# A change to a kernel

A Trainium2 kernel in Tile. Each change is traced through the code before it is run; then its result is given, and at the end why.

## The inputs

From the reference program:

~~~python
D_MODEL = 1024
BATCH = 1
SEQ = 256
DEPTH = 1
HEAD_DIM = 64
GRID_W = 64
NA_HEADS = 8
NA_WIN_ROWS = 8
NA_WIN_COLS = 16
NA_QCOL_BLOCK = 16
NA_KCOL_BLOCK = NA_QCOL_BLOCK + NA_WIN_COLS
DIL_CONFIGS = ((128, 1), (512, 4), (2048, 16))
DIL_HEADS_PER_GROUP = 4
DIL_N_GROUPS = len(DIL_CONFIGS)
DIL_QBLOCK = 64
ROT_DIM = HEAD_DIM // 4
ROPE_THETA = 500000.0
NA_WIDTH = NA_HEADS * HEAD_DIM
DIL_WIDTH = DIL_N_GROUPS * DIL_HEADS_PER_GROUP * HEAD_DIM
DIL_OUT_WIDTH = DIL_HEADS_PER_GROUP * HEAD_DIM
IN_WIDTH = 3 * NA_WIDTH + 3 * DIL_WIDTH + 2 * D_MODEL
PEER_HEADS = 8
PEER_NKEYS = 128
PEER_NEXPERTS = PEER_NKEYS * PEER_NKEYS
PEER_QDIM = 256
PEER_TOPK = 16
PEER_CHUNK = 256
PLE_DIM = 256
RMS_EPS = 1e-6
CHUNK = 64
Q_BLOCK = 128
MIX_WIDTH = D_MODEL
POOL_WIDTH = MIX_WIDTH // 2
POOL_WINDOWS = (2, 4, 8, 16)
POOL_GROUPS = len(POOL_WINDOWS)
POOL_GROUP_DIM = POOL_WIDTH // POOL_GROUPS
ATTN_WIDTH = MIX_WIDTH - POOL_WIDTH
DIFF_HEAD_DIM = 64
D_FF = 2816
EPS = 1e-6
def setup_inputs(seed=0):
    out = dict(first_inputs(seed))
    for name, value in second_inputs(seed + 1).items():
        if name != "x":
            out[name + "_2"] = value
    return out
def setup_inputs(seed=0):
    import zlib
    import numpy as np
    out = dict(_drawn_inputs(seed))
    spreads = {}
    factors = {'qk_norm_na': 3.072,
     'qk_norm_dil': 3.832,
     'norm_ple': 5.058,
     'lambda_q1_2': 2.919,
     'conv_b_2': 5.147,
     'pool_scale_2': 2.752,
     'attn_norm_g_2': 3.005,
     'norm_ffn_g_2': 3.534}
    for name, (base, spread) in spreads.items():
        noise = np.random.default_rng([zlib.crc32(name.encode()), seed]).standard_normal(out[name].shape)
        drawn = base * np.exp(spread * noise) if base else spread * noise
        out[name] = jnp.asarray(drawn.astype(out[name].dtype))
    for name, factor in factors.items():
        out[name] = (out[name] * factor).astype(out[name].dtype)
    return out
~~~

## The kernel

This version passes the check below. Parts that the changes do not touch are left out, as marked.

~~~python
from contextlib import ExitStack, contextmanager
import numpy as np
import concourse.bass as bass
import concourse.tile as tile
from concourse import mybir
from concourse._compat import with_exitstack
F32 = mybir.dt.float32
F32R = mybir.dt.float32r
F16 = mybir.dt.float16
BF = mybir.dt.bfloat16
I32 = mybir.dt.int32
U32 = mybir.dt.uint32
AF = mybir.ActivationFunctionType
OP = mybir.AluOpType
AX = mybir.AxisListType
PSUM = bass.MemoryType.PSUM
P = 128
S = 256
D = 1024
KD = D // P
EPS = 1e-6
NEG = -1.0e30
NKEY = 128
TOPK = 16
NROUTE = 48
NFIRST = 112
TAIL = 2
LJ = 1
TPLE = 3
TMIX = 3
RP = 2
PA = 2
PB = 2
PC = 0
PD = 1
PE_ = 2
PF = 1
# ... lines 38 to 41 left out
DP = 1
ROWAT = 1
DSQ = ((0, 0),)
EARLY = 4
HOOK = 3
ROW2 = 2
KORDER = (0, 2, 1, 3, 4, 6, 5, 7)
WARM = 8
QSTEP = 2
USTEP = 1
STEPS = (2, 1, 2)
WIDTH = (3, 6)
MIX_ORDER = (4, 5, 6, 0, 1, 2, 3, 7)
GSCALE = 16384.0
NPAIR = 22
G_MIX, G_FFN, G_PLE, G_MIX2, G_FFN2 = 0, 8, 16, 24, 32
QK_NA, QK_DIL, P_SCALE, A_GAIN, CONV_W, CONV_B = 40, 42, 44, 48, 52, 184
N_SMALL = 228
C_ID, C_BONE, C_INVF = 0, 128, 256
N_CONST = 257
ROW = [TOPK // (r + 1) for r in range(TOPK)]
OFF = [sum(ROW[:r]) for r in range(TOPK)]
NCAND = sum(ROW)
class HL:
    def __init__(self, hi, lo):
        self.hi, self.lo = hi, lo
    def __getitem__(self, i):
        return HL(self.hi[i], self.lo[i])
class Stream:
    def __init__(self, ctx, tc, nc, units, raw_bufs=4, part_bufs=3):
        self.tc, self.nc, self.units = tc, nc, units
        self.raw_bufs, self.ahead = raw_bufs, part_bufs - 1
        self.raw_pool = ctx.enter_context(tc.tile_pool(name="wraw", bufs=raw_bufs))
        self.part_pools = [ctx.enter_context(tc.tile_pool(name="wpart", bufs=part_bufs))]
        self.raw, self.part = {}, {}
        self.product = None
        self.loaded = self.split_to = self.used = 0
    def extend(self, ctx, bufs):
        self.part_pools.append(ctx.enter_context(self.tc.tile_pool(name="wpart2", bufs=bufs)))
        self.ahead += bufs
    def pieces(self, i, w):
        return [slice(0, w)] if i else [slice(0, w // 2), slice(w // 2, w)]
    def load(self, n):
        while self.loaded < min(n, len(self.units)):
            src = self.units[self.loaded]
            w = src.shape[1]
            r = self.raw_pool.tile([P, 1024], F32, name="wr", tag="wr")
            for c in self.pieces(self.loaded, w):
                self.nc.sync.dma_start(r[:, c], src[:, c])
            self.raw[self.loaded] = (r, w)
            self.loaded += 1
    def split(self, n):
        while self.split_to < min(n, len(self.units)):
            i = self.split_to
            self.load(i + 1)
            r, w = self.raw.pop(i)
            pool = self.part_pools[i % len(self.part_pools)]
            hi = pool.tile([P, 1024], F32R, name="wh", tag="wh")
            lo = pool.tile([P, 1024], F32R, name="wl", tag="wl")
            for c in self.pieces(i, w):
                self.last = [self.nc.scalar.activation(hi[:, c], r[:, c], AF.Copy).ins,
                             self.nc.vector.tensor_tensor(lo[:, c], r[:, c], hi[:, c].bitcast(F32), op=OP.subtract).ins]
            self.part[i] = HL(hi, lo)
            self.split_to += 1
            self.load(self.split_to + self.raw_bufs)
    @contextmanager
    def first(self):
        with ExitStack() as order:
            for e in self.last + ([] if self.product is None else [self.product]):
                order.enter_context(self.tc.issue_after(e))
            yield
    def get(self, ahead=None):
        i = self.used
        self.split(i + 1 + (self.ahead if ahead is None else ahead))
        self.used += 1
        return self.part.pop(i)
class Background:
    def __init__(self, stream):
        self.stream = stream
        self.jobs = []
        self.width = 1
    def add(self, gen):
        self.jobs.append(gen)
    def step(self, n=1):
        for _ in range(n):
            done = []
            for job in self.jobs[:self.width]:
                try:
                    with self.stream.first():
                        next(job)
                except StopIteration:
                    done.append(job)
            self.jobs = [j for j in self.jobs if j not in done]
    def drain(self):
        while self.jobs:
            self.step()
class Order:
    def __init__(self, tc, nc):
        self.tc, self.nc = tc, nc
        self.engines = [e.engine for e in (nc.tensor, nc.vector, nc.scalar)]
        self.start = self.stop = None
        self.last = {}
    def edge(self, after, before):
        info = mybir.DependencyInfo(mybir.DependencyClass.NoSync, mybir.DependencyReason.DATA)
        self.tc.add_manual_dep(after, before.name, info, reason="order")
    def in_turn(self, ins):
        for i, j in zip(ins, ins[1:]):
            self.edge(j.ins, i.ins)
    def begin(self):
        self.close()
        self.start, self.last = len(self.nc.cur_bb.bb.instructions), {}
    def end(self):
        if self.start is None:
            return
        for i in self.nc.cur_bb.bb.instructions[self.start:]:
            if i.engine in self.engines:
                if i.engine in self.last:
                    self.edge(i, self.last[i.engine])
                self.last[i.engine] = i
        self.start, self.stop = None, len(self.nc.cur_bb.bb.instructions)
    def close(self):
        if self.stop is None:
            return
        for i in self.nc.cur_bb.bb.instructions[self.stop:]:
            if i.engine in self.last and i.engine in self.engines[1:]:
                self.edge(i, self.last[i.engine])
        self.stop = None
def pause(n):
    for _ in range(n):
        yield
def run(gen):
    for _ in gen:
        pass
@with_exitstack
def block_kernel(ctx, tc, nc, a, out, dbg=None):
    TT, TS, STT, ACT = nc.vector.tensor_tensor, nc.vector.tensor_scalar, nc.vector.scalar_tensor_tensor, nc.scalar.activation
    MM = nc.tensor.matmul
    def debug(name, ap):
        if dbg is not None and name in dbg:
            nc.sync.dma_start(dbg[name], ap)
    cst = ctx.enter_context(tc.tile_pool(name="cst", bufs=1))
    keep = ctx.enter_context(tc.tile_pool(name="keep", bufs=1))
    pmm = ctx.enter_context(tc.tile_pool(name="pmm", bufs=2, space=PSUM))
    ptr = ctx.enter_context(tc.tile_pool(name="ptr", bufs=2, space=PSUM))
    def even(pool, shape, name, dtype=F32, bufs=None):
        t = pool.tile([P, 512 // (4 if dtype in (F32, U32) else 2)], dtype, name=name, **({} if bufs is None else {"bufs": bufs}))
        n = int(np.prod(shape))
        v = t[:, :n]
        if len(shape) > 1:
            v = v.rearrange("p (a b) -> p a b", a=shape[0])
        return v
    x = keep.tile([P, 2, D], F32, name="x")
    def load_x(n):
        for t in range(2):
            c = slice(n * 512, (n + 1) * 512)
            nc.sync.dma_start(x[:, t, c], a["x"][t][:, c])
    ident = cst.tile([P, P], F32, name="ident")
    nc.scalar.dma_start(ident, a["con"][:, :P])
    load_x(0)
    small = cst.tile([P, N_SMALL], F32, name="small")
    nc.scalar.dma_start(small, a["small"])
    nc.scalar.preload_act_table_set("natural_log_exp_and_others")
    eps = cst.tile([P, 1], F32, name="eps")
    nc.vector.memset(eps, EPS)
    ones = cst.tile([P, P], F32, name="ones")
    nc.vector.memset(ones, 1.0)
    p = ptr.tile([P, P], F32, name="warm", tag="mm")
    for i in range(WARM):
        nc.tensor.matmul(p, lhsT=ones, rhs=ones, start=True, stop=True)
    mhalf = cst.tile([P, 2], F32, name="mhalf")
    nc.vector.memset(mhalf, -0.5)
    identb = cst.tile([P, P], BF, name="identb")
    nc.vector.tensor_copy(identb, ident)
    sums = cst.tile([P, 8], F32, name="sums")
    cst.tile([P, 32], F32, name="room")
# ... lines 217 to 234 left out
    for g in range(NPAIR):
        units += [a["w_up"][g], a["w_up"][NPAIR + g]]
        if g > 2:
            units.append(a["w_down"][g - 3])
    units += [a["w_down"][g] for g in range(NPAIR - 3, NPAIR)]
    st = Stream(ctx, tc, nc, units, raw_bufs=4, part_bufs=3)
    st.load(1)
    load_x(1)
    st.load(4)
    bg = Background(st)
    order = Order(tc, nc)
    hT = HL(keep.tile([P, KD, S], F32R, name="h_hi"), keep.tile([P, KD, S], F32R, name="h_lo"))
    def mm3(o, l, r, start, stop):
        MM(o, lhsT=l.hi, rhs=r.hi, start=start, stop=False)
        MM(o, lhsT=l.hi, rhs=r.lo, start=False, stop=False)
        st.product = MM(o, lhsT=l.lo, rhs=r.hi, start=False, stop=stop).ins
    def split(dst, src):
        ins = ACT(dst.hi, src, AF.Copy)
        TT(dst.lo, src, dst.hi.bitcast(F32), op=OP.subtract)
        return ins
    def even_odd(ap):
        return ap.rearrange("p (t n) -> p n t", t=2)
    def in_order(ap):
        return ap.rearrange("p (n t) -> p n t", t=2)
    def rms_rstd(pool, small_pool=None):
        if small_pool is not None or isinstance(pool, type):
            own = small_pool or pool
            ss, rstd = own.tile([P, 2, 2], F32, name="ss"), own.tile([P, 2], F32, name="rstd")
        else:
            ss, rstd = even(pool, (2, 2), "ss"), even(pool, (2,), "rstd")
        for n in range(2):
            for t in range(2):
                junk = pool.tile([P, 512], BF, name=f"junk{int((n, t) in DSQ)}", bufs=1)
                c = slice(n * 512, (n + 1) * 512)
                if (n, t) in DSQ:
                    STT(junk, x[:, t, c], 1.0 / D, x[:, t, c], op0=OP.mult, op1=OP.mult, accum_out=ss[:, n, t:t + 1])
                else:
                    ACT(junk, x[:, t, c], AF.Square, scale=1.0 / 32, accum_out=ss[:, n, t:t + 1])
        STT(ss[:, 0, :], ss[:, 0, :], EPS, ss[:, 1, :], op0=OP.add, op1=OP.add)
        order.end()
        nc.gpsimd.tensor_tensor(rstd, ss[:, 0, :], mhalf, op=OP.pow)
        return rstd
    class Norm:
        def __init__(self, g0, ordered=False, second=None):
            self.g0, self.ordered, self.tiles, self.second = g0, ordered, {}, second
        def transposes(self, t, n):
            for k2 in (2 * n, 2 * n + 1):
                if k2 not in self.tiles:
                    if self.second is None and k2 >= 2:
                        p = pacc.tile([P, 512], F32, name=f"acc{2 * (k2 - 2)}")
                    else:
                        p = (ptr if k2 < 2 else self.second).tile([P, 512], F32, name="tr", tag="mm")
                    self.tiles[k2] = p.rearrange("p (j s) -> p j s", j=2)
                for j in range(2):
                    k = 2 * k2 + j
                    nc.tensor.transpose(self.tiles[k2][:, j, t * P:(t + 1) * P], x[:, t, k * P:(k + 1) * P], ident)
        def evacuate(self, n, part=slice(0, 4)):
            for k in KORDER[4 * n:4 * n + 4][part]:
                g = small[:, self.g0 + k:self.g0 + k + 1]
                src, dst = self.tiles[k // 2][:, k % 2, :], hT[:, k, :]
                if self.ordered:
                    src, dst = even_odd(src), HL(in_order(dst.hi), in_order(dst.lo))
                ACT(dst.hi, src, AF.Identity, scale=g)
                STT(dst.lo, src, g, dst.hi.bitcast(F32), op0=OP.mult, op1=OP.subtract)
        def rest(self):
            self.transposes(1, 1)
            self.evacuate(1)
    def token_row(pool, rstd, ordered=False):
        dg = pool.tile([P, 2, P], F32, name="dg", bufs=1)
        for t in range(2):
            TS(dg[:, t, :], ident, rstd[:, t:t + 1], None, op0=OP.mult)
        p = ptr.tile([P, S], F32, name="row", tag="mm")
        MM(p, lhsT=ones, rhs=dg, start=True, stop=True)
        row = pool.tile([P, S], F32, name="row", bufs=1)
        if ordered:
            ACT(in_order(row), even_odd(p), AF.Copy)
        else:
            ACT(row, p, AF.Copy)
        return row
    def rescale(pool, row, dst, bufs=2):
        for k in range(0, KD, 2):
            r = pool.tile([P, 2, S], F32, name="rsc", bufs=bufs)
            TT(r, hT.hi[:, k:k + 2, :].bitcast(F32), hT.lo[:, k:k + 2, :].bitcast(F32), op=OP.add)
            TT(r, r, row[:, None, :].to_broadcast([P, 2, S]), op=OP.mult)
            split(dst[:, k:k + 2, :], r)
            yield
    def feature_unit(o, w, rhs, half=None):
        for i, k in enumerate(KORDER):
            if i == HOOK and half is not None:
                half()
            mm3(o, w[:, k * P:(k + 1) * P], rhs[:, k, :], i == 0, i == KD - 1)
    def new_acc():
        return [pacc.tile([P, 512], F32, name=f"acc{i}") for i in range(4)]
    def token_unit(acc, w, lhs, k, first, last):
        for t in range(2):
            for n in range(2):
                mm3(acc[2 * t + n], lhs[:, k, t * P:(t + 1) * P], w[:, n * 512:(n + 1) * 512], first, last)
    def finish(acc, lhs_k, add, norm=None, tokens_first=False):
        if norm is not None:
            order.begin()
        ws = [st.get(len(lhs_k) - 1 - i) for i in range(len(lhs_k))]
        quarters = [(t, n) for t in range(2) for n in range(2)] if tokens_first else [(t, n) for n in range(2) for t in range(2)]
        for b, (t, n) in enumerate(quarters):
            for i, w in enumerate(ws):
                l, k = lhs_k[i]
                mm3(acc[2 * t + n], l[:, k, t * P:(t + 1) * P], w[:, n * 512:(n + 1) * 512], False, i == len(ws) - 1)
            add(t, n)
            if len(st.part_pools) > 1:
                st.split(st.used + max(1, b))
            elif b in (1, 3):
                st.split(st.used + b // 2 + 1)
            if norm is not None and b:
                if b == 3:
                    norm.evacuate(0, slice(EARLY, 4))
                norm.transposes(*quarters[b - 1])
                if b == 2:
                    norm.evacuate(0, slice(0, EARLY))
    def token_stage(acc, lhs, ks, add, norm, then={}, tail=None):
        tail = tail or TAIL
        for i, k in enumerate(ks[:-tail]):
            token_unit(acc, st.get(0 if i in then and not i else None), lhs, k, i == 0, False)
            if i in then:
                then[i]()
        finish(acc, [(lhs, k) for k in ks[-tail:]], add, norm)
    def add_to_x(acc):
        def add(t, n):
            c = slice(n * 512, (n + 1) * 512)
            TT(x[:, t, c], x[:, t, c], acc[2 * t + n], op=OP.add)
        return add
    with ExitStack() as ph:
        big = ph.enter_context(tc.tile_pool(name="b1", bufs=1))
        norm = Norm(G_MIX, second=ptr)
        for n in range(2):
            for t in range(2):
                if (t, n) != (1, 1):
                    norm.transposes(t, n)
            if n == 0:
                norm.evacuate(0)
        bones = big.tile([P, P], F32R, name="bones")
        rot = big.tile([P, 2, S], F32, name="rot")
        nc.sync.dma_start(rot, a["rot"])
        mask = big.tile([P, 2, 512], BF, name="mask")
        with tc.tile_pool(name="mraw", bufs=1) as nr:
            mraw = nr.tile([P, 1024], F32, name="mraw")
            nc.sync.dma_start(mraw, a["dil_mask"])
            nc.vector.tensor_copy(mask.rearrange("p a b -> p (a b)"), mraw)
            raw = nr.tile([P, P], F32, name="bones_raw")
            nc.sync.dma_start(raw, a["con"][:, C_BONE:C_BONE + P])
            ACT(bones, raw, AF.Copy)
        tiny = ph.enter_context(tc.tile_pool(name="t1", bufs=2))
        tiny.tile([P, 24], F32, name="room")
        wk = ph.enter_context(tc.tile_pool(name="w1", bufs=2))
        qkd = big.tile([P, 2, 6, S], F32, name="qkd")
        qka = big.tile([P, 2, 4, S], F32, name="qka")
        vv = big.tile([P, 2, 1280], F32, name="vv")
        gates = big.tile([P, 16, S], F32, name="gates")
        o_na = HL(big.tile([P, 4, S], F32R, name="ona_h"), big.tile([P, 4, S], F32R, name="ona_l"))
        o_dil = HL(big.tile([P, 2, S], F32R, name="odil_h"), big.tile([P, 2, S], F32R, name="odil_l"))
        banks = ExitStack()
        psc = banks.enter_context(tc.tile_pool(name="psc", bufs=2, space=PSUM))
        def head_norm(raw, sq, dst, g0, rope):
            ss = ptr.tile([P, 2, S], F32, name="tr", tag="mm")
            MM(ss, lhsT=bones, rhs=sq.hi, start=True, stop=False)
            MM(ss, lhsT=bones, rhs=sq.lo, start=False, stop=True)
            yield
            rs = wk.tile([P, 2, S], F32, name="rs")
            ACT(rs, ss, AF.Ln, scale=1.0 / 64, bias=eps)
            ACT(rs, rs, AF.Exp, scale=-0.5)
            qn = wk.tile([P, 2, S], F32, name="qn") if rope else dst
            for w in range(2):
                STT(qn[:, w, :], raw[:, w, :], small[:, g0 + w:g0 + w + 1], rs[:, w, :], op0=OP.mult, op1=OP.mult)
            yield
            if rope:
                r2 = wk.tile([P, 2, S], F32, name="r2")
                nc.vector.stream_shuffle(r2, qn, [i + 8 if i < 8 else i - 8 if i < 16 else i for i in range(32)])
                TT(qn, qn, rot[:, 0:1, :].to_broadcast([P, 2, S]), op=OP.mult)
                TT(r2, r2, rot[:, 1:2, :].to_broadcast([P, 2, S]), op=OP.mult)
                TT(dst, qn, r2, op=OP.add)
        def scores():
            return psc.tile([P, 1024], F32, name="sc")
        def dilated(cj):
            yield from pause(PA)
            both = [scores() for _ in range(2)]
            ins = []
            for qt in range(2):
                for sc in both:
                    ins.append(MM(sc[:, qt * 512:(qt + 1) * 512], lhsT=identb, rhs=mask[:, qt, :], start=True, stop=False))
            for qt in range(2):
                q = slice(qt * P, (qt + 1) * P)
                for g in range(3):
                    for h, sc in enumerate(both):
                        row = slice(64 * h, 64 * h + 64)
                        o = sc[:, qt * 512:(qt + 1) * 512]
                        o, keys = (o[:, :S], slice(0, S)) if g == 0 else (o[:, (g + 1) * P:(g + 2) * P], q)
                        ins.append(MM(o, lhsT=qkd[row, 0, 2 * g + cj, q], rhs=qkd[row, 1, 2 * g + cj, keys], start=False, stop=g == 2))
            order.in_turn(ins)
            yield
            rest = [dilated_rest(2 * cj + h, sc) for h, sc in enumerate(both)]
            for job in rest:
                bg.add(job)
                next(job)
        def dilated_rest(j, sc):
            po, cj = 64 * (j % 2), j // 2
            row = slice(po, po + 64)
            mx = tiny.tile([P, 8], F32, name="mx")
            nc.vector.tensor_reduce(mx[:, 0:2], sc.rearrange("p (a b) -> p a b", a=2), axis=AX.X, op=OP.max)
            TS(mx[:, 2:4], mx[:, 0:2], -0.125, None, op0=OP.mult)
            pr = wk.tile([P, 2, 512], F32, name="pr", tag="pr")
            for qt in range(2):
                ACT(pr[:, qt, :], sc[:, qt * 512:(qt + 1) * 512], AF.Exp, scale=0.125, bias=mx[:, 2 + qt:3 + qt], accum_out=mx[:, 4 + qt:5 + qt])
            nc.vector.reciprocal(mx[:, 6:8], mx[:, 4:6])
            for qt in range(2):
                TS(pr[:, qt, :], pr[:, qt, :], mx[:, 6 + qt:7 + qt], None, op0=OP.mult)
            yield from pause(1 + PB)
            pT = wk.tile([P, 4, S], F32, name="pT", tag="pT")
            for qt in range(2):
                p = ptr.tile([P, 4, P], F32, name="tr", tag="mm")
                for i in range(4):
                    nc.tensor.transpose(p[:, i, :], pr[:, qt, i * P:(i + 1) * P], ident)
                yield
                ACT(pT[:, :, qt * P:(qt + 1) * P], p, AF.Copy)
            yield from pause(PC)
            pv = ptr.tile([P, S], F32, name="pv", tag="mm")
            c = 512 + j * 64
            for kt in range(2):
                MM(pv[row, :], lhsT=vv[:, kt, c:c + 64], rhs=pT[:, kt, :], start=kt == 0, stop=False)
            for g in (1, 2):
                for t in range(2):
                    q = slice(t * P, (t + 1) * P)
                    MM(pv[row, q], lhsT=vv[:, t, c + g * S:c + g * S + 64], rhs=pT[:, g + 1, q], start=False, stop=g == 2 and t == 1)
            yield
            split(HL(o_dil.hi[row, cj, :], o_dil.lo[row, cj, :]), pv[row, :])
        def neighbourhood(hp):
            bias = wk.tile([P, 4, S], F32, name="pr", tag="pr")
            nc.sync.dma_start(bias, a["na_bias"][hp])
            yield
            yield from pause(PD)
            sc = scores()
            ins = []
            for qt in range(2):
                for hh in range(2):
                    i, po = 2 * hh + qt, 64 * hh
                    ins.append(MM(sc[:, i * S:(i + 1) * S], lhsT=qka[po:po + 64, 0, hp, qt * P:(qt + 1) * P],
                                  rhs=qka[po:po + 64, 1, hp, :], start=True, stop=True))
            order.in_turn(ins)
            yield
            pr = bias.rearrange("p a b -> p (a b)")
            STT(pr, sc, 0.125, pr, op0=OP.mult, op1=OP.add)
            mx = tiny.tile([P, 12], F32, name="mxn")
            nc.vector.tensor_reduce(mx[:, 0:4], pr.rearrange("p (a b) -> p a b", a=4), axis=AX.X, op=OP.max, negate=True)
            for i in range(4):
                ACT(pr[:, i * S:(i + 1) * S], pr[:, i * S:(i + 1) * S], AF.Exp, bias=mx[:, i:i + 1], accum_out=mx[:, 4 + i:5 + i])
            nc.vector.reciprocal(mx[:, 8:12], mx[:, 4:8])
            for i in range(4):
                TS(pr[:, i * S:(i + 1) * S], pr[:, i * S:(i + 1) * S], mx[:, 8 + i:9 + i], None, op0=OP.mult)
            yield from pause(1 + PE_)
            pT = wk.tile([P, 2, 2, S], F32, name="pTn", tag="pT")
            for hh in range(2):
                for qt in range(2):
                    p = ptr.tile([P, 2, P], F32, name="trn", tag="mm")
                    for kt in range(2):
                        c = (2 * hh + qt) * S + kt * P
                        nc.tensor.transpose(p[:, kt, :], pr[:, c:c + P], ident)
                    yield
                    ACT(pT[:, hh, :, qt * P:(qt + 1) * P], p, AF.Copy)
            yield from pause(PF)
            pv = ptr.tile([P, S], F32, name="pvn", tag="mm")
            for hh in range(2):
                for kt in range(2):
                    c = (2 * hp + hh) * 64
                    MM(pv[64 * hh:64 * hh + 64, :], lhsT=vv[:, kt, c:c + 64], rhs=pT[:, hh, kt, :], start=kt == 0, stop=kt == 1)
            yield
            neighbourhood.last = split(o_na[:, hp, :], pv)
        hP = mT = HL(big.tile([P, KD, S], F32R, name="hp_h"), big.tile([P, KD, S], F32R, name="hp_l"))
        for i, (c, n) in enumerate(((512, 512), (1024, 256), (0, 512))):
            ps = scores()
            per = 1024 // n
            for kk in range(KD // per):
                w = st.get(None if i or kk else 0)
                for kw in range(per):
                    k, cw = per * kk + kw, slice(kw * n, (kw + 1) * n)
                    for t in range(2):
                        mm3(ps[:, t * 512:t * 512 + n], hT[:, k, t * P:(t + 1) * P], w[:, cw], k == 0, k == 7)
                if i == 0 and kk == 0:
                    norm.rest()
                if i == 0 and kk == 1:
                    rstd = rms_rstd(wk, tiny)
            for t in range(2):
                ACT(vv[:, t, c:c + n], ps[:, t * 512:t * 512 + n], AF.Identity, scale=rstd[:, t:t + 1])
            if i == 0:
                run(rescale(wk, token_row(wk, rstd), hP))
        def heads(raw, sq, dst, g0, rope, jobs):
            yield from head_norm(raw, sq, dst, g0, rope)
            for job in jobs:
                bg.add(job)
        bg.width = WIDTH[0]
        late = ()
        for i in range(10):
            ps = pmm.tile([P, 2, S], F32, name="mm", tag="mm")
            for j in range(2):
                feature_unit(ps[:, j, :], st.get(), hP)
                if j == LJ:
                    run(late)
                bg.step(STEPS[0])
            raw = wk.tile([P, 2, S], F32, name="raw", bufs=3)
            ACT(raw, ps, AF.Copy)
            sf = wk.tile([P, 2, S], F32, name="sf")
            ACT(sf, ps, AF.Square)
            sq = HL(wk.tile([P, 2, S], F32R, name="sq_h"), wk.tile([P, 2, S], F32R, name="sq_l"))
            split(sq, sf)
            if i < 6:
                cj, g = divmod(i, 3)
                jobs = [dilated(cj)] if g == 2 else []
                late = heads(raw, sq, qkd[:, :, 2 * g + cj, :], QK_DIL, True, jobs)
            else:
                late = heads(raw, sq, qka[:, :, i - 6, :], QK_NA, False, [neighbourhood(i - 6)])
        for i in range(8):
            ps = pmm.tile([P, 2, S], F32, name="mm", tag="mm")
            for j in range(2):
                feature_unit(ps[:, j, :], st.get(), hP)
                if i == 0 and j == LJ:
                    run(late)
                bg.step(STEPS[1])
            ACT(gates[:, 2 * i:2 * i + 2, :], ps, AF.Copy)
        bg.drain()
        banks.close()
        banks = ExitStack()
        pacc = banks.enter_context(tc.tile_pool(name="pacc", bufs=1, space=PSUM))
        with tc.issue_after(neighbourhood.last.ins):
            for i in range(4):
                ACT(gates[:, i::4, :], gates[:, i::4, :], AF.Sigmoid)
        def branch(c):
            w = st.get()
            ps = pmm.tile([P, 2, S], F32, name="mm", tag="mm")
            for k in range(4):
                mm3(ps[:, 0, :], w[:, k * P:(k + 1) * P], o_na[:, k, :], k == 0, k == 3)
            for k in range(2):
                mm3(ps[:, 1, :], w[:, (4 + k) * P:(5 + k) * P], o_dil[:, k, :], k == 0, k == 1)
            m = wk.tile([P, 2, S], F32, name="mg")
            TT(m, ps, gates[:, c::8, :], op=OP.mult)
            ms = wk.tile([P, S], F32, name="ms")
            TT(ms, m[:, 0, :], m[:, 1, :], op=OP.add)
            split(mT[:, c, :], ms)
        acc = new_acc()
        for k in range(TAIL):
            branch(k)
        for k in range(KD - TAIL):
            branch(k + TAIL)
            token_unit(acc, st.get(), mT, k, k == 0, False)
        norm = Norm(G_FFN)
        finish(acc, [(mT, k) for k in range(KD - TAIL, KD)], add_to_x(acc), norm)
        debug("x1", x)
    with ExitStack() as ph:
        big = ph.enter_context(tc.tile_pool(name="b2", bufs=1))
        wk = ph.enter_context(tc.tile_pool(name="w2", bufs=2))
        G = big.tile([P, NFIRST, S], F32, name="G")
        sel = big.tile([P, S // 4, 4, 4], F16, name="sel")
        iota2 = big.tile([P, NKEY, 2], F16, name="iota2")
# ... lines 593 to 595 left out
        def scratch(n, shape=None, dtype=F32):
            v = work[:, used[0]:used[0] + n]
            used[0] += n
            if dtype != F32:
                v = v.bitcast(dtype)
            if shape is not None:
                names = "abcd"[:len(shape)]
                v = v.rearrange(f"p ({' '.join(names)}) -> p {' '.join(names)}", **dict(zip(names, shape)))
            return v
        class Scratch:
            @staticmethod
            def tile(shape, dtype, name, bufs=1):
                return scratch(int(np.prod(shape[1:])) // (2 if dtype == BF else 1), tuple(shape[1:]) if len(shape) > 2 else None, dtype)
# ... lines 609 to 617 left out
        sc = scratch(128, (8, TOPK))
# ... lines 619 to 629 left out
        def top16(src, vals, idx):
            nc.vector.max(vals[:, 0:8], src)
            nc.vector.max_index(idx[:, 0:8], vals[:, 0:8], src)
            nc.vector.match_replace(src, vals[:, 0:8], src, -3.0e38)
            nc.vector.max(vals[:, 8:16], src)
            nc.vector.max_index(idx[:, 8:16], vals[:, 8:16], src)
        def lists(i):
            for t in range(2):
                for j in range(2):
                    yield
                    top16(sS[t][:, 2 * i + j, :], vs[t][:, i, j, :], ixs[t][:, i, j, :])
        def scores(i):
            p = ptr.tile([P, 2, 2, NKEY], F32, name="trs", tag="mm")
            for t in range(2):
                for j in range(2):
                    MM(p[:, t, j, :], lhsT=qT[:, 2 * i + j, t * P:(t + 1) * P], rhs=kT[:, j, :], start=True, stop=True)
            for t in range(2):
                ACT(sS[t][:, 2 * i:2 * i + 2, :], p[:, t], AF.Identity, scale=rstd[:, t:t + 1])
            bg.add(lists(i))
        normed = ExitStack()
        hp = normed.enter_context(tc.tile_pool(name="hp", bufs=1))
        hP = HL(hp.tile([P, KD, S], F32R, name="hp_h"), hp.tile([P, KD, S], F32R, name="hp_l"))
        bg.width = 1
        for i in range(8):
            ps = pmm.tile([P, 2, S], F32, name="mm", tag="mm")
# ... lines 655 to 671 left out
        def tree(m, out):
            for n in (8, 4, 2):
                TT(m[:, :, :n], m[:, :, :n], m[:, :, n:2 * n], op=OP.add)
            TT(out, m[:, :, 0], m[:, :, 1], op=OP.add)
        def routing(t):
# ... lines 677 to 717 left out
            p = ptr.tile([P, 2, P], F16, name="tri", tag="mm")
            for i in range(2):
                nc.tensor.transpose(p[:, i, :], ids[:, i].rearrange("p k h -> p (k h)"), identh)
            pg = ptr.tile([P, P], F32, name="trr", tag="mm")
# ... lines 722 to 729 left out
        def gate_group(g, n):
            sl = slice(4 * g, 4 * g + 4)
            o = wk.tile([P, 4, 2, NKEY, 2], F16, name="onehot", tag="act")
# ... lines 733 to 737 left out
            p = ptr.tile([P, 4, NKEY], F32, name="trg", tag="mm")
# ... lines 739 to 748 left out
        def slot(i):
            return G[:, i, :] if i < NFIRST else G2[:, i - NFIRST, :]
        done = 0
        for i in range(NKEY):
            ps = pacc.tile([P, 512], F32, name=f"acc{i % 6 - 2}") if i % 6 > 1 else pmm.tile([P, 512], F32, name="mm", tag="mm")
# ... lines 754 to 762 left out
            if i == 7:
                normed.close()
                G2 = ph.enter_context(tc.tile_pool(name="G2", bufs=1)).tile([P, NKEY - NFIRST, S], F32, name="G2")
            n = 4 * done
            if n:
                ge = wk.tile([P, S], F32, name="ge")
# ... lines 769 to 781 left out
        held = []
        for i in range(NKEY):
            if i % 2 == 0:
                av = wk.tile([P, 2, 2, S], F32R, name="av", tag="act")
# ... lines 786 to 791 left out
        norm = Norm(G_PLE, second=pmm)
# ... lines 793 to 796 left out
    tab = tables.enter_context(tc.tile_pool(name="tables", bufs=1))
    trig = tab.tile([P, 2, S], F32, name="trig")
# ... lines 799 to 802 left out
    band = tab.tile([P, 4, 2, S], F32, name="band")
    pw = tab.tile([P, 4, P], F32, name="pw")
    def make_tables():
        invf = even(tab, (1,), "invf")
        nc.sync.dma_start(invf, a["con"][:, C_INVF:])
        posi = tab.tile([P, S], I32, name="posi")
        nc.sync.dma_start(posi, a["positions"].partition_broadcast(P))
        ang = tab.tile([P, S], F32, name="ang")
        nc.vector.tensor_copy(ang, posi)
        TS(ang, ang, invf, None, op0=OP.mult)
        rnd = tab.tile([P, S], F32, name="rnd")
        TS(rnd, ang, float(np.float32(1.0 / (2.0 * np.pi))), None, op0=OP.mult)
        TS(rnd, rnd, 12582912.0, None, op0=OP.add)
        TS(rnd, rnd, -12582912.0, None, op0=OP.add)
        rest = 2.0 * np.pi
# ... lines 818 to 821 left out
        wrap = tab.tile([P, S], F32, name="wrap")
# ... lines 823 to 829 left out
        lamr = tab.tile([P, 4, 64], F32, name="lamr")
# ... lines 831 to 837 left out
        cm = tab.tile([P, P], F32, name="cm")
# ... lines 839 to 844 left out
    with ExitStack() as ph:
        big = ph.enter_context(tc.tile_pool(name="b3", bufs=1))
        wk = ph.enter_context(tc.tile_pool(name="w3", bufs=2))
        pp = big.tile([P, 4, 512], F32, name="pp")
        def embed():
            praw = big.tile([P, 2, S], F32, name="praw")
            nc.sync.dma_start(praw, a["p"])
            pT = HL(big.tile([P, 2, S], F32R, name="p_h"), big.tile([P, 2, S], F32R, name="p_l"))
            split(pT, praw)
            wp = [st.get(1), st.get(1)]
            for i in range(4):
                t, n = divmod(i, 2)
                ps = pmm.tile([P, 512], F32, name="pp", tag="mm")
                for k in range(2):
                    mm3(ps, pT[:, k, t * P:(t + 1) * P], wp[k][:, n * 512:(n + 1) * 512], k == 0, k == 1)
                ACT(pp[:, i, :], ps, AF.Copy)
        acc = new_acc()
        sg = big.tile([P, 4, 512], F32, name="sg")
        rstd = None
        def begin():
            nonlocal rstd
            order.end()
            norm.rest()
            rstd = rms_rstd(wk)
            make_tables()
        def add(t, n):
            i, c = 2 * t + n, slice(n * 512, (n + 1) * 512)
            ACT(sg[:, i, :], acc[i], AF.Sigmoid, scale=rstd[:, t:t + 1])
            TT(sg[:, i, :], sg[:, i, :], pp[:, i, :], op=OP.mult)
            TT(x[:, t, c], x[:, t, c], sg[:, i, :], op=OP.add)
# ... lines 875 to 877 left out
    with ExitStack() as ph:
        big = ph.enter_context(tc.tile_pool(name="b4", bufs=1))
        wk = ph.enter_context(tc.tile_pool(name="w4", bufs=2))
        qk = big.tile([P, 2, 4, S], F32, name="qk")
        vp = big.tile([P, 2, 2, 512], F32, name="vp")
        mix = HL(big.tile([P, KD, S], F32R, name="mx_h"), big.tile([P, KD, S], F32R, name="mx_l"))
        def rope(raw, dst):
            r2 = wk.tile([P, 2, S], F32, name="r2")
            nc.vector.stream_shuffle(r2, raw, [i ^ 16 for i in range(32)])
            r1 = wk.tile([P, 2, S], F32, name="r1")
            TT(r1, raw, trig[:, 0:1, :].to_broadcast([P, 2, S]), op=OP.mult)
            TT(r2, r2, trig[:, 1:2, :].to_broadcast([P, 2, S]), op=OP.mult)
            TT(dst, r1, r2, op=OP.add)
        def differential(h):
            yield from pause(D0)
            base = psc.tile([P, 2, 512], F32, name="sc")
# ... lines 894 to 906 left out
            for qt in range(2):
# ... lines 908 to 912 left out
                pr = wk.tile([P, 2, e], F32, name=f"prd{qt}")
# ... lines 914 to 921 left out
            p = ptr.tile([P, 3, P], F32, name="tra", tag="mm")
# ... lines 923 to 926 left out
            aT = wk.tile([P, 3, P], F32, name="aT")
            ACT(aT, p, AF.Copy)
            yield from pause(1 + D2)
            po_ = ptr.tile([P, 2, P], F32, name="tro", tag="mm")
# ... lines 931 to 936 left out
            on = wk.tile([P, 2, P], F32, name="on")
# ... lines 938 to 944 left out
            p = ptr.tile([P, S], F32, name="trx", tag="mm")
# ... lines 946 to 948 left out
            of = wk.tile([P, S], F32, name="of")
            TS(even_odd(of), in_order(p), small[:, A_GAIN + h:A_GAIN + h + 1], 1.0 - lam_init, op0=OP.mult, op1=OP.mult)
            split(mix[:, 4 + h, :], of)
        def pooling(g):
            p = ptr.tile([P, S], F32, name="trp", tag="mm")
# ... lines 954 to 956 left out
            dT = wk.tile([P, S], F32, name="dT")
            ACT(dT, p, AF.Copy)
            yield from pause(1 + DP)
            p = ptr.tile([P, S], F32, name="trq", tag="mm")
            MM(p, lhsT=pw[:, g, :], rhs=dT, start=True, stop=True)
            yield
            of = wk.tile([P, S], F32, name="of")
            TS(of, p, small[:, P_SCALE + g:P_SCALE + g + 1], None, op0=OP.mult)
            split(mix[:, g, :], of)
        def token_block(then={}):
            ps = pmm.tile([P, 2, S], F32, name="mm", tag="mm")
# ... lines 968 to 981 left out
        def to_values(which, c, ps):
            for t in range(2):
                ACT(vp[:, which, t, c * S:(c + 1) * S], ps[:, t, :], AF.Identity, scale=rstd[:, t:t + 1])
        def begin2():
            nonlocal rstd
            norm2.rest()
            rstd = rms_rstd(wk)
        def rows2():
            nonlocal rstd
            row = token_row(wk, rstd, True)
            p = ptr.tile([P, 2, P], F32, name="trr", tag="mm")
            for t in range(2):
                nc.tensor.transpose(p[:, t, :], row[:, t * P:(t + 1) * P], ident)
            rstd = even(wk, (2,), "rstdn")
            nc.vector.tensor_copy(rstd, p[:, :, 0])
            TT(trig, trig, row[:, None, :].to_broadcast([P, 2, S]), op=OP.mult)
        bg.width = WIDTH[1]
# ... lines 999 to 1001 left out
        psc = banks.enter_context(tc.tile_pool(name="psc", bufs=2, space=PSUM))
# ... lines 1003 to 1005 left out
        for h in range(4):
            ps = pmm.tile([P, 2, S], F32, name="mm", tag="mm")
# ... lines 1008 to 1010 left out
            raw = wk.tile([P, 2, S], F32, name="raw", bufs=3)
# ... lines 1012 to 1023 left out
        pacc = banks.enter_context(tc.tile_pool(name="pacc", bufs=1, space=PSUM))
        debug("mix", mix.hi.bitcast(F32))
        acc = new_acc()
        norm = Norm(G_FFN2, ordered=True)
        token_stage(acc, mix, MIX_ORDER, add_to_x(acc), norm, tail=TMIX)
        debug("x4", x)
    tables.close()
    with ExitStack() as ph:
        big = ph.enter_context(tc.tile_pool(name="b5", bufs=1))
        wk = ph.enter_context(tc.tile_pool(name="w5", bufs=2))
        fg = big.tile([P, D], F32, name="fg")
        nc.sync.dma_start(fg, a["final_g"].partition_broadcast(P))
        acc = new_acc()
        def up(j, g):
            ps = (ptr if j else pmm).tile([P, 1, S], F32, name="up", tag="mm")
            first = g == 0 and j == 0
            feature_unit(ps[:, 0, :], st.get(0 if first else None), hT, norm.rest if first else None)
            return ps[:, 0, :]
        def gated(g, pair):
            ys = []
            for j, ps in enumerate(pair):
                ct = j * NPAIR + g
                taps = [small[:, CONV_W + 3 * ct + i:CONV_W + 3 * ct + i + 1] for i in range(3)]
                u = wk.tile([P, S], F32, name=f"u{j}")
                TT(u, ps, row, op=OP.mult)
                y = wk.tile([P, S], F32, name=f"y{j}")
# ... lines 1050 to 1053 left out
            sl = wk.tile([P, S], F32, name="sl")
            ACT(sl, ys[0], AF.Silu)
            sm = wk.tile([P, S], F32, name="sm")
            TT(even_odd(sm), in_order(sl), in_order(ys[1]), op=OP.mult)
            f = HL(wk.tile([P, 1, S], F32R, name="f_h", bufs=4), wk.tile([P, 1, S], F32R, name="f_l", bufs=4))
# ... lines 1059 to 1076 left out
        held = [(f, 0) for f in fs[NPAIR - TAIL:]]
        order.close()
        ss = even(big, (2, 2), "ss_out")
        rstd = even(big, (2,), "rstd_out")
        ys = [wk.tile([P, D], F32, name="yo") for _ in range(2)]
        def add(t, n):
            add_to_x(acc)(t, n)
            c = slice(n * 512, (n + 1) * 512)
            junk = wk.tile([P, 512], BF, name="junk")
            ACT(junk, x[:, t, c], AF.Square, scale=1.0 / 32, accum_out=ss[:, t, n:n + 1])
            TT(ys[t][:, c], x[:, t, c], fg[:, c], op=OP.mult)
            if n == 0:
                return
            TS(ss[:, t, 0:1], ss[:, t, 0:1], ss[:, t, 1:2], EPS, op0=OP.add, op1=OP.add)
            nc.gpsimd.tensor_tensor(rstd[:, t:t + 1], ss[:, t, 0:1], mhalf[:, 0:1], op=OP.pow)
            for i in range(2) if t else ():
                TS(ys[i][:, :512], ys[i][:, :512], rstd[:, i:i + 1], None, op0=OP.mult)
                ACT(ys[i][:, 512:], ys[i][:, 512:], AF.Identity, scale=rstd[:, i:i + 1])
                for c in (slice(0, 512), slice(512, D)):
                    nc.sync.dma_start(out[i][:, c], ys[i][:, c])
        finish(acc, held, add, tokens_first=True)
        debug("x5", x)
    banks.close()
EVEN_ODD = np.concatenate([np.arange(0, S, 2), np.arange(1, S, 2)])
ROPE = np.tile(np.concatenate([np.arange(16) + o for o in (0, 32, 16, 48)]), 2)
def _cols(w):
    k, n = w.shape
    return w.reshape(k // P, P, n // P, P).transpose(2, 1, 0, 3).reshape(n // P, P, k)
def _blocks(w, c=S):
    n, k = w.shape[1], 1024 // c
    return w.reshape(KD // k, k, P, n // c, c).transpose(3, 0, 2, 1, 4).reshape(n // c * (KD // k), P, k * c)
def _per_partition(v):
    return np.asarray(v).reshape(-1, P).T
# ... lines 1110 to 1144 left out
    row, col = np.divmod(np.arange(S), 64)
# ... lines 1146 to 1166 left out
    rot = np.zeros((P, 2, S), np.float32)
# ... lines 1168 to 1180 left out
def kernel(**inputs):
    import concourse.bacc as bacc
    from concourse.bass_utils import run_bass_kernel_spmd
    arrays = _arrays(inputs)
    nc = bacc.Bacc("TRN2", target_bir_lowering=False, num_devices=1)
    a = {n: nc.dram_tensor(f"in_{n}_dram", v.shape, mybir.dt.from_np(v.dtype), kind="ExternalInput").ap() for n, v in arrays.items()}
    out = nc.dram_tensor("out_0_dram", (2, P, D), F32, kind="ExternalOutput").ap()
    with tile.TileContext(nc) as tc:
        block_kernel(tc, nc, a, out)
    r = run_bass_kernel_spmd(nc, [{f"in_{n}_dram": v for n, v in arrays.items()}], core_ids=[0])
    return r.results[0]["out_0_dram"].transpose(1, 0, 2).reshape(1, S, D)
~~~

## The check

Each version is built for the chip and then run in the instruction-level simulator with its race detector on. The run must end, and the outputs must be finite and agree with the reference within bounds. A version can fail by a data race, a semaphore race, a deadlock, NaN or inf, wrong values, a read of memory that it has not written, or a refusal by the build. The simulator fills memory that was never written with NaN and refuses most reads of bytes that still belong to an earlier tile. Tile gives a tile its slot at its first write; tiles of one tag take their slots in the order in which the code first writes them, while other ready work may be reordered; a deadlock over slots is found when the kernel is built.

## Change 1, to the kernel above

~~~diff
--- before.py
+++ after.py
@@ -29,7 +29,7 @@
 TPLE = 3
 TMIX = 3
 RP = 2
-PA = 2
+PA = 4
 PB = 2
 PC = 0
 PD = 1
@@ -47,6 +47,7 @@
 ROW2 = 2
 KORDER = (0, 2, 1, 3, 4, 6, 5, 7)
 WARM = 8
+FILL = 5
 QSTEP = 2
 USTEP = 1
 STEPS = (2, 1, 2)
@@ -80,7 +81,7 @@
         self.part_pools.append(ctx.enter_context(self.tc.tile_pool(name="wpart2", bufs=bufs)))
         self.ahead += bufs
     def pieces(self, i, w):
-        return [slice(0, w)] if i else [slice(0, w // 2), slice(w // 2, w)]
+        return [slice(0, w)] if i > 1 else [slice(0, w // 2), slice(w // 2, w)]
     def load(self, n):
         while self.loaded < min(n, len(self.units)):
             src = self.units[self.loaded]
@@ -238,7 +239,7 @@
             units.append(a["w_down"][g - 3])
     units += [a["w_down"][g] for g in range(NPAIR - 3, NPAIR)]
     st = Stream(ctx, tc, nc, units, raw_bufs=4, part_bufs=3)
-    st.load(1)
+    st.load(2)
     load_x(1)
     st.load(4)
     bg = Background(st)
@@ -277,6 +278,7 @@
     class Norm:
         def __init__(self, g0, ordered=False, second=None):
             self.g0, self.ordered, self.tiles, self.second = g0, ordered, {}, second
+            self.last = {}
         def transposes(self, t, n):
             for k2 in (2 * n, 2 * n + 1):
                 if k2 not in self.tiles:
@@ -287,7 +289,7 @@
                     self.tiles[k2] = p.rearrange("p (j s) -> p j s", j=2)
                 for j in range(2):
                     k = 2 * k2 + j
-                    nc.tensor.transpose(self.tiles[k2][:, j, t * P:(t + 1) * P], x[:, t, k * P:(k + 1) * P], ident)
+                    self.last[n] = nc.tensor.transpose(self.tiles[k2][:, j, t * P:(t + 1) * P], x[:, t, k * P:(k + 1) * P], ident)
         def evacuate(self, n, part=slice(0, 4)):
             for k in KORDER[4 * n:4 * n + 4][part]:
                 g = small[:, self.g0 + k:self.g0 + k + 1]
@@ -372,13 +374,12 @@
                 norm.evacuate(0)
         bones = big.tile([P, P], F32R, name="bones")
         rot = big.tile([P, 2, S], F32, name="rot")
-        nc.sync.dma_start(rot, a["rot"])
         mask = big.tile([P, 2, 512], BF, name="mask")
-        with tc.tile_pool(name="mraw", bufs=1) as nr:
-            mraw = nr.tile([P, 1024], F32, name="mraw")
+        def constants():
+            mraw, raw = gates[:, 0:4, :].rearrange("p a b -> p (a b)"), gates[:, 4, :P]
+            nc.sync.dma_start(rot, a["rot"])
             nc.sync.dma_start(mraw, a["dil_mask"])
             nc.vector.tensor_copy(mask.rearrange("p a b -> p (a b)"), mraw)
-            raw = nr.tile([P, P], F32, name="bones_raw")
             nc.sync.dma_start(raw, a["con"][:, C_BONE:C_BONE + P])
             ACT(bones, raw, AF.Copy)
         tiny = ph.enter_context(tc.tile_pool(name="t1", bufs=2))
@@ -392,6 +393,8 @@
         o_dil = HL(big.tile([P, 2, S], F32R, name="odil_h"), big.tile([P, 2, S], F32R, name="odil_l"))
         banks = ExitStack()
         psc = banks.enter_context(tc.tile_pool(name="psc", bufs=2, space=PSUM))
+        p = psc.tile([P, 1024], F32, name="sc")
+        order.in_turn([norm.last[0]] + [nc.tensor.matmul(p[:, :P], lhsT=ones, rhs=ones, start=True, stop=True) for _ in range(FILL)])
         def head_norm(raw, sq, dst, g0, rope):
             ss = ptr.tile([P, 2, S], F32, name="tr", tag="mm")
             MM(ss, lhsT=bones, rhs=sq.hi, start=True, stop=False)
@@ -429,41 +432,38 @@
                         ins.append(MM(o, lhsT=qkd[row, 0, 2 * g + cj, q], rhs=qkd[row, 1, 2 * g + cj, keys], start=False, stop=g == 2))
             order.in_turn(ins)
             yield
-            rest = [dilated_rest(2 * cj + h, sc) for h, sc in enumerate(both)]
-            for job in rest:
-                bg.add(job)
-                next(job)
-        def dilated_rest(j, sc):
-            po, cj = 64 * (j % 2), j // 2
-            row = slice(po, po + 64)
-            mx = tiny.tile([P, 8], F32, name="mx")
-            nc.vector.tensor_reduce(mx[:, 0:2], sc.rearrange("p (a b) -> p a b", a=2), axis=AX.X, op=OP.max)
-            TS(mx[:, 2:4], mx[:, 0:2], -0.125, None, op0=OP.mult)
-            pr = wk.tile([P, 2, 512], F32, name="pr", tag="pr")
+            prs = []
+            for sc in both:
+                mx = tiny.tile([P, 8], F32, name="mx")
+                nc.vector.tensor_reduce(mx[:, 0:2], sc.rearrange("p (a b) -> p a b", a=2), axis=AX.X, op=OP.max)
+                TS(mx[:, 2:4], mx[:, 0:2], -0.125, None, op0=OP.mult)
+                pr = wk.tile([P, 2, 512], F32, name="pr", tag="pr")
+                for qt in range(2):
+                    ACT(pr[:, qt, :], sc[:, qt * 512:(qt + 1) * 512], AF.Exp, scale=0.125, bias=mx[:, 2 + qt:3 + qt], accum_out=mx[:, 4 + qt:5 + qt])
+                nc.vector.reciprocal(mx[:, 6:8], mx[:, 4:6])
+                for qt in range(2):
+                    TS(pr[:, qt, :], pr[:, qt, :], mx[:, 6 + qt:7 + qt], None, op0=OP.mult)
+                prs.append(pr)
+            yield from pause(1 + PB)
+            pTs = [wk.tile([P, 4, S], F32, name="pT", tag="pT") for _ in prs]
             for qt in range(2):
-                ACT(pr[:, qt, :], sc[:, qt * 512:(qt + 1) * 512], AF.Exp, scale=0.125, bias=mx[:, 2 + qt:3 + qt], accum_out=mx[:, 4 + qt:5 + qt])
-            nc.vector.reciprocal(mx[:, 6:8], mx[:, 4:6])
-            for qt in range(2):
-                TS(pr[:, qt, :], pr[:, qt, :], mx[:, 6 + qt:7 + qt], None, op0=OP.mult)
-            yield from pause(1 + PB)
-            pT = wk.tile([P, 4, S], F32, name="pT", tag="pT")
-            for qt in range(2):
-                p = ptr.tile([P, 4, P], F32, name="tr", tag="mm")
-                for i in range(4):
-                    nc.tensor.transpose(p[:, i, :], pr[:, qt, i * P:(i + 1) * P], ident)
+                ps = [ptr.tile([P, 4, P], F32, name="tr", tag="mm") for _ in prs]
+                for p, pr in zip(ps, prs):
+                    for i in range(4):
+                        nc.tensor.transpose(p[:, i, :], pr[:, qt, i * P:(i + 1) * P], ident)
                 yield
-                ACT(pT[:, :, qt * P:(qt + 1) * P], p, AF.Copy)
+                for p, pT in zip(ps, pTs):
+                    ACT(pT[:, :, qt * P:(qt + 1) * P], p, AF.Copy)
             yield from pause(PC)
             pv = ptr.tile([P, S], F32, name="pv", tag="mm")
-            c = 512 + j * 64
-            for kt in range(2):
-                MM(pv[row, :], lhsT=vv[:, kt, c:c + 64], rhs=pT[:, kt, :], start=kt == 0, stop=False)
-            for g in (1, 2):
-                for t in range(2):
-                    q = slice(t * P, (t + 1) * P)
-                    MM(pv[row, q], lhsT=vv[:, t, c + g * S:c + g * S + 64], rhs=pT[:, g + 1, q], start=False, stop=g == 2 and t == 1)
-            yield
-            split(HL(o_dil.hi[row, cj, :], o_dil.lo[row, cj, :]), pv[row, :])
+            ins = []
+            for i, (g, kt, q) in enumerate([(0, 0, slice(0, S)), (0, 1, slice(0, S))] + [(g, t, slice(t * P, (t + 1) * P)) for g in (1, 2) for t in range(2)]):
+                for h, pT in enumerate(pTs):
+                    c = 512 + (2 * cj + h) * 64 + g * S
+                    ins.append(MM(pv[64 * h:64 * h + 64, q], lhsT=vv[:, kt, c:c + 64], rhs=pT[:, g + 1 if g else kt, q], start=i == 0, stop=i == 5))
+            order.in_turn(ins)
+            yield
+            split(o_dil[:, cj, :], pv)
         def neighbourhood(hp):
             bias = wk.tile([P, 4, S], F32, name="pr", tag="pr")
             nc.sync.dma_start(bias, a["na_bias"][hp])
@@ -499,10 +499,12 @@
                     ACT(pT[:, hh, :, qt * P:(qt + 1) * P], p, AF.Copy)
             yield from pause(PF)
             pv = ptr.tile([P, S], F32, name="pvn", tag="mm")
-            for hh in range(2):
-                for kt in range(2):
+            ins = []
+            for kt in range(2):
+                for hh in range(2):
                     c = (2 * hp + hh) * 64
-                    MM(pv[64 * hh:64 * hh + 64, :], lhsT=vv[:, kt, c:c + 64], rhs=pT[:, hh, kt, :], start=kt == 0, stop=kt == 1)
+                    ins.append(MM(pv[64 * hh:64 * hh + 64, :], lhsT=vv[:, kt, c:c + 64], rhs=pT[:, hh, kt, :], start=kt == 0, stop=kt == 1))
+            order.in_turn(ins)
             yield
             neighbourhood.last = split(o_na[:, hp, :], pv)
         hP = mT = HL(big.tile([P, KD, S], F32R, name="hp_h"), big.tile([P, KD, S], F32R, name="hp_l"))
@@ -519,10 +521,12 @@
                     norm.rest()
                 if i == 0 and kk == 1:
                     rstd = rms_rstd(wk, tiny)
+                if i == 0 and kk == 2:
+                    constants()
+                if i == 1 and kk == 0:
+                    run(rescale(wk, token_row(wk, rstd), hP))
             for t in range(2):
                 ACT(vv[:, t, c:c + n], ps[:, t * 512:t * 512 + n], AF.Identity, scale=rstd[:, t:t + 1])
-            if i == 0:
-                run(rescale(wk, token_row(wk, rstd), hP))
         def heads(raw, sq, dst, g0, rope, jobs):
             yield from head_norm(raw, sq, dst, g0, rope)
             for job in jobs:
~~~

### Trace

1. Hunks in order.
- `PA` 2 to 4: more idle steps before `dilated` takes its `scores()` tiles.
- `FILL = 5`: new constant.
- `pieces`: units 0 and 1 are loaded and split in halves.
- `st.load(2)` before `load_x(1)`: order of DMAs on the sync queue, tag `wr`.
- `Norm.last`: keeps the last transpose per `n`.
- `constants()`: pool `mraw` removed; `gates[:, 0:4, :]` and `gates[:, 4, :P]` stage the mask and `bones`; the `rot` load moves in.
- Filler: one `psc` tile named `sc`, five matmuls into `p[:, :P]`, chained after `norm.last[0]`.
- `dilated` absorbs `dilated_rest`: two each of `mx`, `pr`, `pT`, `ptr` tag `mm` tiles at once; one shared `pv`, heads interleaved.
- `neighbourhood`: `kt` outer, `hh` inner into `pv`.
- `constants()` called at i=0, kk=2; `rescale` moved to i=1, kk=0.

2. Stream. `load` and `split` call `pieces` with the same index, so unit 1 is written and read as `[0:w//2]`, `[w//2:w]`, covering it fully. `load(2)` then `load(4)` take four of four `wr` slots. The split of unit 0 needs only its DMA.

3. Constants. Is staging in `gates` legal and ordered? `gates[:, 0:4, :]` is 4×256 = 1024 contiguous fp32 columns, the old `mraw` shape; `gates[:, 4, :P]` is [128,128] fp32 at column 1024, disjoint. For i=0, n=512, per=2, kk runs 0..3, so kk=2 occurs once. `gates` exists by then. First readers: `bones` in `head_norm`, `rot` in the rope branch, `mask` in `dilated`, all traced in the `range(10)` loop after the call. `ACT(gates[:, 2*i:2*i+2, :], ps)` later overwrites rows 0..4 on the same tile, a write-after-read that Tile tracks against the copies. All 16 rows are rewritten before the sigmoid. Removing the pool needs no more SBUF.

4. Rescale. For i=1, n=256, per=4, kk runs 0..1, so the call occurs once. `rstd` comes from i=0, kk=1; `hT` is complete after `norm.rest()` at kk=0. `hP` is first read in `feature_unit` after the loop. `token_row` takes a `ptr` slot; the norm's four tiles were all evacuated by `rest`. The open group in `ps` lies in `psc`, another bank.

5. Filler. `norm.last[0]` is set by `transposes(1, 0)`; `in_turn` reads `.ins` of builder results, as for `MM`. Output is 128 fp32 columns, within one bank; `ones` is memset earlier. Does the chain cycle? Fillers follow tile 1's last transpose and need a `psc` slot. PSUM: `pmm` 2 + `ptr` 2 + `psc` 2×2 = 8 banks, unchanged since tag `sc` and size [P,1024] match. The filler takes slot A, i=0 slot B, i=1 waits for the filler's release, which depends only on its five matmuls. `start=True` at k=0 clears bits in each bank `ps` writes. The tile has no reader; its release depends on all accessors, which are the writes.

6. Job timing for `dilated`. Each `next` count: 1–4 pause; 5 scores; 6 softmax and first pause; 7, 8 pause; 9 transposes qt0 (two `mm` tiles); 10 copies, transposes qt1; 11 copies, `pv` matmuls (PC=0); 12 split. Each feature unit gives 2 steps, each i gives 4. `run(late)` sits at j=1 before that unit's steps; `head_norm` allocates, reads and finishes its `ss` tile inside one `run`.
- `dilated(0)` is added at i=3, j=1: nexts 1–2 there, 3–6 in i=4, 7–8 at i=5 j=0, then `run(late)`, 9–10 at i=5 j=1, 11–12 at i=6 j=0.
- At each `run(late)` it holds no `ptr` slot: after next 8 none; after next 12 none. The danger would be `ss` traced between transposes and copies with both slots held; next 10's tiles are copied at next 11, before i=6's `run(late)`.
- `dilated(1)` is added at i=6, j=1, the same phase: 1–2 there, 3–6 in i=7, 7–8 at i=8 j=0, 9–10 at i=8 j=1, 11–12 at i=9 j=0.

7. Overlap with `neighbourhood`. Its nexts: 1 bias DMA (tag `pr`); 2 pause; 3 scores; 4 softmax; 5, 6 pause; 7 `pT`, transposes; 8, 9, 10 copy and transposes; 11 last copy, pause; 12 `pv`; 13 split. Call D the step count of `dilated(1)`.
- n(0) is added at i=7, j=1, and its next 1 falls on D5. Trace order for tag `pr` (bufs=2): D5 writes n0's bias; D6 then writes pr0 and pr1.
- Slots: both are free after `dilated(0)`. bias0 takes A, pr0 takes B, pr1 must wait for a release.
- B is released after pr0's qt1 transposes (D10). A is released after n0's last transposes of `pr`.

8. Is there a cycle around pr1? `psc` order: D5 writes sc0, sc1 (dilated is first in the job list); n0's `scores()` comes at its next 3, D7. It needs a `psc` slot: sc0 is released after the Exp into pr0, which has a slot, so n0's scores and softmax can run. n0 then needs `pT` and `mm` slots.
- Tag `mm` order at D9: ps0 (pr0, qt0), ps1 (pr1, qt0). ps1's first write reads pr1. D10: ps0' (pr0, qt1), ps1'. Tiles of one tag are first written in code order, so ps0' cannot be written before ps1.
- ps1 needs pr1 written; pr1 needs slot A or B. B needs pr0's qt1 transposes into ps0', which follow ps1. That path is closed.
- A needs n0's transposes, nexts 7–10, at D11 to D14. Their `trn` tiles carry tag `mm` in `ptr` and are written in code after ps1. That path is closed as well.

9. Check of the alignment. i=6 gives `late = heads(..., [neighbourhood(0)])`, run at i=7, j=1. D1–2 fall at i=6 j=1, D3–4 at i=7 j=0, D5–6 at i=7 j=1 after `run(late)`. Width is 3, the list is [dilated(1), n0], since `dilated(0)` ended at i=6 j=0. Step D5: dilated scores, then n0's `dma_start(bias, ...)`. Step D6: pr0, pr1. So the order bias0, pr0, pr1 holds, and three live `pr` tiles meet two slots. In the passing code PA=2 put both `pr` writes at D4, before bias0, and each `dilated_rest` freed its own tile; the new PA=4 moves them behind bias0. `wk` has bufs=2 and the `pr` calls give no override. The cycle: pr1 waits for a release; both releases need `mm` tiles ordered after ps1; ps1 reads pr1. Even pr1's missing Exp keeps sc1 held.

10. Remaining places. Shared `pv`: head 0 writes partitions 0–63, head 1 64–127; the Trainium skill, PSUM — Partial Sum Buffer, states that groups in different quadrants of one bank are independent, so each `start` at i=0 clears only its own half. Both use K=128, the same row tile. Indices: c = 512 + j·64 + g·256 matches the old code, maximum 512+192+512+64 = 1280, the width of `vv`; `pT` index is kt for g=0 and g+1 otherwise. `split(o_dil[:, cj, :], pv)` reads a fully written tile. The `neighbourhood` interleave closes on the same quadrant rule.

11. Weighing. Values, shapes and reads close in steps 2–5 and 10. Steps 7–9 give a slot cycle over tags `pr` and `mm` fixed by code order, independent of timing. It should be found when the kernel is built, before any run, as a deadlock.

Verdict before the run: it deadlocks (chance of passing: 8 in 100).

### Result

The version deadlocked.

~~~text
DeadlockException: Deadlock detected!
Tile pr_1200 (needed by I-1201, InstActivation from kernel.py::442) is waiting for a slot of tag 'pr' (without tag= or offset=, a tile's tag is its name) of pool 'w1' (bufs=2); all of that tag's slots are held by pr_1186, pr_1191.
Tile wh_2126 (needed by I-2128, InstActivation from kernel.py::103) is waiting for a slot of tag 'wh' (without tag= or offset=, a tile's tag is its name) of pool 'wpart' (bufs=3); all of that tag's slots are held by wh_2015, wh_2050, wh_2095.
Tile wr_2130 (needed by I-2131, InstDMACopy from kernel.py::91) is waiting for a slot of tag 'wr' (without tag= or offset=, a tile's tag is its name) of pool 'wraw' (bufs=4); all of that tag's slots are held by wr_1986, wr_2019, wr_2054, wr_2099.
If the tiles on a line above must be live at the same time, raise bufs= for their tag or give some of them another tag.
  line 1192, in kernel: with tile.TileContext(nc) as tc:
~~~

## Trying a fix

Steps 7 to 9 found it. `pr_1200`, needed at line 442, is pr1; `pr_1186` and `pr_1191` are bias0 and pr0, the holders of pool `w1` (bufs=2). The `wh` and `wr` lines are stalls behind it. `PA = 4` put both `pr` writes after bias0; they must precede it.

~~~diff
--- before.py
+++ after.py
@@ -30,5 +30,5 @@
 TMIX = 3
 RP = 2
-PA = 4
+PA = 3
 PB = 2
 PC = 0
~~~

With `PA = 3`, `dilated(1)` takes scores at D4 and both `pr` tiles at D5. It stands before n0 in the job list, so the order is pr0, pr1, bias0. Both are freed by the D9 transposes, which need nothing of n0. At i=8's `run(late)` both `mm` slots are held, but their copies at D9 do not depend on `ss`. No tile or space is added. A fault hidden by the build error remains the main risk. Chance of passing: 82 in 100.

The patched version passed the check.

The run confirms that the slot cycle is gone and that it hid no second fault from the check; the patched version was not run on a chip. The patch cures the fault and gives up one of the two added pauses. "they must precede it" is too strong: that holds for two slots with the transposes of the two heads interleaved and those of `bias` written in code after them, into tiles of the same tag `mm`. A third slot for tag `pr`, in `dilated` and `neighbourhood` alike, was not tried. `FILL` and the interleaving were not tested alone.

## Why change 1 failed

The deciding rule comes from the check: tiles of one tag are first written in code order. A waiting tile therefore also blocks any tile of tag `mm` written in code after the one that its reader fills, and both possible releases lay behind such tiles. Before the change, `PA = 2` had the softmax at the 4th step, so the heads' `pr` tiles were written before `bias` and were freed by transposes that do not depend on it.

On a chip. The build stops while the instructions are being ordered, so no program exists and nothing reaches a chip.

The trace in hindsight. Steps 7 to 9 decided the verdict and hold, and the message matches them: an activation waits for a `pr` slot.

The trace named no second fault. Step 6's "danger" of `ss` traced with both `mm` slots held does occur in the patched version: the qt=0 transposes fall on the 8th step, just before `run(late)` at i=8. That version passes, so it is no fault there.

The pass bears out step 5's release of the unread filler tile for the check. Step 8's claim that n0's scores and softmax can run is not tested alone for the failing order.

To carry over. When a change alters a pause count or merges background generators that share a pool tag, list that tag's first writes step by step across all live jobs. For any tile beyond `bufs`, check that some holder's release does not depend, through any chain, on the waiting tile, on a later tile of its tag, or on a tile of another tag written in code after a tile of that same other tag that a reader of the waiting tile fills.
